# A change to a kernel

A Trainium2 kernel in raw Bass for eight cores. Each change is traced through the code before it is run; then its result is given, and at the end why.

## The inputs

From the reference program:

~~~python
D_MODEL = 1024
BATCH = 8
SEQ = 2048
DEPTH = 1
DEC_BATCH = 128
DEC_SEQ = 1
PAST_LEN = 16384
PAGE_SIZE = 128
POOL_WINDOWS = (2, 4, 8, 16)
N_POOL_GROUPS = len(POOL_WINDOWS)
POOL_WIDTH = D_MODEL // 2
POOL_GROUP = POOL_WIDTH // N_POOL_GROUPS
POOL_STATE = max(POOL_WINDOWS) - 1
GMLP_WIDTH = D_MODEL // 2
N_GMLP_GROUPS = 4
GMLP_GROUP = GMLP_WIDTH // N_GMLP_GROUPS
CHUNK = 128
D_FF = -(-8 * D_MODEL // (3 * 256)) * 256
IN_WIDTH = POOL_WIDTH + 2 * GMLP_WIDTH + 2 * D_MODEL
EPS = 1e-6
kernel_name = "pool_gmlp_gated_hybrid_step"
def setup_inputs(seed: int = 0) -> dict:
    key = jax.random.key(seed)
    ks = jax.random.split(key, 20)
    f32 = jnp.float32
    def nrm(k, shape, scale):
        return jax.random.normal(k, shape, f32) * scale
    def gain(k, shape):
        return 1.0 + 0.02 * jax.random.normal(k, shape, f32)
    return {
        "x_prompt": nrm(ks[0], (BATCH, SEQ, D_MODEL), 1.0),
        "x_sample": nrm(ks[1], (DEC_BATCH, DEC_SEQ, D_MODEL), 1.0),
        "state_pool": nrm(ks[2], (DEPTH, DEC_BATCH, POOL_STATE, POOL_WIDTH), 1.0),
        "w_in": nrm(ks[3], (DEPTH, D_MODEL, IN_WIDTH), D_MODEL ** -0.5),
        "g_mix": gain(ks[4], (DEPTH, D_MODEL)),
        "w_pool": nrm(ks[5], (DEPTH, N_POOL_GROUPS, POOL_GROUP, POOL_GROUP), POOL_GROUP ** -0.5),
        "s_pool": gain(ks[6], (DEPTH, POOL_WIDTH)),
        "w_s": nrm(ks[7], (DEPTH, N_GMLP_GROUPS, CHUNK, CHUNK), CHUNK ** -0.5),
        "b_s": gain(ks[8], (DEPTH, N_GMLP_GROUPS, CHUNK)),
        "g_v": gain(ks[9], (DEPTH, GMLP_WIDTH)),
        "w_pool_out": nrm(ks[10], (DEPTH, POOL_WIDTH, D_MODEL), POOL_WIDTH ** -0.5),
        "w_gmlp_out": nrm(ks[11], (DEPTH, GMLP_WIDTH, D_MODEL), GMLP_WIDTH ** -0.5),
        "w_out": nrm(ks[12], (DEPTH, D_MODEL, D_MODEL), D_MODEL ** -0.5),
        "g_ffn": gain(ks[13], (DEPTH, D_MODEL)),
        "w_gate": nrm(ks[14], (DEPTH, D_MODEL, D_FF), D_MODEL ** -0.5),
        "w_up": nrm(ks[15], (DEPTH, D_MODEL, D_FF), D_MODEL ** -0.5),
        "w_down": nrm(ks[16], (DEPTH, D_FF, D_MODEL), D_FF ** -0.5),
        "g_final": gain(ks[17], (D_MODEL,)),
    }
~~~

## The kernel

This version passes the check below. Parts that the changes do not touch are left out, as marked.

~~~python
import numpy as np
from contextlib import ExitStack
import concourse.bass as bass
import concourse.mybir as mybir
from concourse.bass_utils import run_bass_kernel_spmd
F32 = mybir.dt.float32
F16 = mybir.dt.float16
AF = mybir.ActivationFunctionType
ALU = mybir.AluOpType
D = 1024
DFF = 2816
NF = DFF // 128
SEQ = 2048
NSMP = 16
NCORES = 8
NT = SEQ // 128
# ... lines 17 to 19 left out
HTOK = TOK // 2
NJ = 3
WJ = HTOK // NJ
NXS = 6
# ... lines 24 to 89 left out
    def at(self, name, *key):
        if self.writing:
            return self.sems[OWN_STEP.get(name, name)], self.value[(name,) + key]
        return None, 1
# ... lines 94 to 96 left out
    def transpose(self, **kw):
        return self
    def activation(self, **kw):
        return self
# ... lines 101 to 118 left out
    def wait_ge(self, sem, value):
        return self
def product_list():
    out = []
    steps = [(p, j) for p in range(4) for j in range(NJ)]
    out += [('G', 0, 0), ('G', 1, 0)]
    for i, (p, j) in enumerate(steps):
        nxt = steps[i + 1] if i + 1 < len(steps) else None
        out.append(('M', p, j, 0))
        if nxt:
            out.append(('G', 2 * nxt[0], nxt[1]))
        out.append(('M', p, j, 1))
        if nxt:
            out.append(('G', 2 * nxt[0] + 1, nxt[1]))
    out += [('W', t) for t in WO_ORDER]
    for gi in range(2):
        out += [('F', f, j) for (f, j) in F_ORDER[gi]]
        for i, t in enumerate(PAIRS[gi]):
            out.append(('D', gi, t))
# ... lines 138 to 144 stand in the diff
    + [(7, 2), (8, 2), (7, 0), (8, 0), (9, 2), (9, 0), (7, 1), (8, 1), (9, 1)],
    [(f, j) for f in range(10, 19) for j in range(NJ)]
# ... lines 147 to 149 left out
PROD = product_list()
NP = len(PROD)
INDEX = {p: n for n, p in enumerate(PROD)}
def kind(n):
    return PROD[n][0] if 0 <= n < NP else None
def ring_of(p):
    return p[1] if p[0] == 'G' else 8 + p[1]
# ... lines 157 to 167 left out
def build_nc():
    nc = bass.Bass("TRN2", target_bir_lowering=False, dynamic_dma_scratch_size=4096)
    def din(name, shape):
        return nc.dram_tensor(name, list(shape), F32, kind="ExternalInput").ap()
    def dout(name, shape):
        return nc.dram_tensor(name, list(shape), F32, kind="ExternalOutput").ap()
# ... lines 174 to 183 left out
    xd = nc.dram_tensor("xd", [SEQ, D], F32, kind="Internal").ap()
    st3 = st.rearrange("(b k) c -> b k c", k=15)
    es = ExitStack()
    with es:
        def sb(name, shape, dt):
            return es.enter_context(nc.sbuf_tensor(name, list(shape), dt))
# ... lines 190 to 194 left out
        X = sb("X", [128, NXS + 1, XW], F32)
        Fr = sb("Fr", [128, 4472], F32)
# ... lines 197 to 209 left out
        PS = [es.enter_context(nc.psum_tensor("ps%d" % i, [128, 512], F32)) for i in range(8)]
# ... lines 211 to 246 left out
        hb = [Sx[:, 8 * HTOK + i * 1032:8 * HTOK + i * 1032 + 1024] for i in range(4)]
        hb.append(Fr[:, 3952:3952 + 512].bitcast(F16))
        gffn = Fr[:, 3440:3440 + 512].bitcast(F16)
        gfin = Fr[:, 3440:3440 + 1024]
        zeros = Pr[:, 0, 1408:2048]
        slots = [X[:, i, :] for i in range(NXS + 1)] + [Pr[:, r, :].bitcast(F32) for r in range(12)]
# ... lines 253 to 332 left out
        def width(n):
            return 512 if kind(n) == 'D' else WJ
# ... lines 335 to 343 left out
            return PS[nr3(n)]
        def bank4(n):
# ... lines 346 to 357 stand in the diff
        up, up16, at = S.up, S.up16, S.at
        place = {}
        SEG = [[(0, 128), (128, 128), (256, 256)], [(512, 256), (768, 256)], [(1024, 512)], [(1536, 512)]]
        HBN = {t: i % 5 for i, t in enumerate([0, 1, 2, 3, 4, 5, 6, 7, NT, 8, 9, 10, 11, 12, 13, 14, 15])}
# ... lines 362 to 367 left out
        wo_w = [spare[:, k, :] for k in range(4)] + [mgo[:, k, :] for k in range(3)] \
            + [Fr[:, 3952:3952 + 512].bitcast(F16)]
# ... lines 370 to 381 stand in the diff
        LOADED = [(0, t) for t in (3, 4, 5, 6, 7)] + [(1, t) for t in before[1]]
        BLOCK_FIRST = {}
        for n_, p_ in enumerate(PROD):
# ... lines 385 to 389 left out
        for f_ in range(10):
            for j_ in range(NJ):
                ROW_FIRST[INDEX['F', f_, j_]] = ('x%d' % slot_w[ROW_TILE[f_]], 'x1', ROW_TILE[f_])
# ... lines 393 to 401 left out
        def before4(n):
            m = n - 2
            while m >= 0:
                if kind(m) in ('G', 'M', 'F', 'D'):
                    return FREES4[kind(m)] + (m,)
                m -= 2
            return place['left'][nr4(n)]
        RING_SUMS = {min(RING_LAST[r - 3] + 5, RING_FIRST[r] - 1): r for r in range(3, 30)}
        FF = [INDEX[('F',) + F_ORDER[gi][0]] for gi in range(2)]
        DOWN_AFTER = {8 + 3 + i: (0, 1 + i) for i in range(4)}
        DOWN_AFTER.update({8 + 13 + i: (1, i) for i in range(6)})
        DOWN_SUMS = {FF[0] + 6: (0, 0)}
        for r_, d_ in sorted(DOWN_AFTER.items()):
            n_ = RING_LAST[r_ - 3] + 7
# ... lines 416 to 422 stand in the diff
        def colsum(c, t):
            if c == 'z':
                return ss[:, 4 * 17 + (t > 7):4 * 17 + (t > 7) + 1]
            return ss[:, 4 * NORMS.index(t) + SUMS[c]:4 * NORMS.index(t) + SUMS[c] + 1]
        def colrs(c, t):
            return rs[:, 4 * NORMS.index(t) + SUMS[c]:4 * NORMS.index(t) + SUMS[c] + 1]
        def tensor_program(e):
            left = {}
            def take(b, what, freed):
                if b in left:
                    e.wait_ge(*at(*left[b]))
                left[b] = freed
                place[what] = b
# ... lines 436 to 439 left out
            def chain_of(out, pairs, start=True, stop=True, more=False):
                ins = None
                for i, (l, r) in enumerate(pairs):
                    ins = e.matmul(out=out, lhsT=l, rhs=r, start=(start and i == 0),
                                   stop=(stop and i == len(pairs) - 1), skip_group_check=more)
                return ins
            def transposes(t):
                R = rows_of(t)
                e.wait_ge(*at('hn', t))
                p = take(NORMS.index(t) % 2, ('tr', t), ('h', t))
                pb = p[:, :].bitcast(F16).rearrange("p (k t) -> p k t", k=8)
                ins = None
                for kc in range(8):
                    ins = e.transpose(out=pb[:, kc, :R], in_=hb[HBN[t]][:R, kc * 128:(kc + 1) * 128],
                                      identity=ident_b[:R, :R])
                ins.then_inc(*up('tr', t))
            def a_segment(b, g, s):
                c0, w = SEG[b][s]
                if s == 0:
                    i = 4 * b + g
                    take((2, 3, 5, 6)[i] if b == 0 else 2 + i % 2, ('a', b, g), ('ac', b, g))
                if b == 0 and s == 0:
                    e.wait_ge(*at('w%d' % g, 'a', g))
                e.wait_ge(*at('h', (c0 + w) // 128 - 1))
                out = PS[place['a', b, g]][:, c0 - 512 * b:c0 - 512 * b + w]
                ins = chain_of(out, [(a_w[g][:, k * 128:(k + 1) * 128], hT[:, k, c0:c0 + w]) for k in range(8)])
                if s == len(SEG[b]) - 1:
                    ins.then_inc(*up('a', b, g))
            def v_part(t, j):
# ... lines 469 to 475 left out
                ins = chain_of(PS[place['v', t]][:, :], pairs, start=(j == 0), stop=(j == 3))
                if j == 3:
                    ins.then_inc(*up('v', t))
# ... lines 479 to 483 left out
            def v_tile(t):
                R = rows_of(t)
# ... lines 486 to 488 left out
                chain_of(p[:R, :], pairs).then_inc(*up('v', t))
            def u_tile(b, g):
                p = next_bank(('u', b, g), ('ug', b, g))
                if b == 0:
                    e.wait_ge(*at('w%d' % (8 + g), 'u', g))
                if g == 0:
                    e.wait_ge(*at('h', 4 * b + 3))
                c0 = 512 * b
                chain_of(p[:, :], [(spare[:, g, k * 128:(k + 1) * 128], hT[:, k, c0:c0 + 512]) for k in range(8)]) \
                    .then_inc(*up('u', b, g))
            def spatial(b, g):
                p = next_bank(('sp', b, g), ('sg', b, g))
                if b == 0 and g == 0:
                    e.wait_ge(*at('wst', 3))
                if g == 0:
                    e.wait_ge(*at('vn', 4 * b + 3))
                for j in range(4):
                    ins = e.matmul(out=p[:, j * 128:(j + 1) * 128], lhsT=vtok[:, (4 * b + j) % 8, g * 128:(g + 1) * 128],
                                   rhs=wsT[:, g, :], start=True, stop=True)
                ins.then_inc(*up('sp', b, g))
            def four_by_eight(p, w, *key):
                for g in range(4):
                    ins = chain_of(p[:, g * 16:(g + 1) * 16],
                                   [(w[g][:, k * 128:(k + 1) * 128], hT[:, k, SEQ:TOK]) for k in range(8)])
                ins.then_inc(*up(*key))
# ... lines 514 to 544 left out
            a_segment(1, 0, 0)
            a_segment(1, 1, 0)
# ... lines 547 to 551 left out
            a_segment(1, 0, 1)
            for t in range(4):
                v_part(t, 3)
            a_segment(1, 1, 1)
            ring[0] = 0
            u_tile(0, 0)
            a_segment(1, 2, 0)
# ... lines 559 to 584 stand in the diff
                    e.wait_ge(*at('w%d' % g, 'po', g))
                    e.wait_ge(*at('wpt', g))
                chain_of(next_bank(('wp', i), ('wpc', i))[:, :], [(wpTb[:, g, :], mgo[:, g, h * 512:(h + 1) * 512])]) \
# ... lines 588 to 591 left out
            for g in range(4):
                chain_of(take(2 + g % 2, ('csm', g), ('cs', g))[:, 0:NSMP],
                         [(stb[:120, i, g * 128:(g + 1) * 128], sel[:120, i, g, :]) for i in range(2)]) \
                    .then_inc(*up('csm', g))
            p = take(2, 'atr', ('atc',))
            e.wait_ge(*at('asx'))
# ... lines 598 to 608 stand in the diff
            p = take(3, 'vst', ('ss1',))
            for g in range(4):
                ins = e.transpose(out=p[:, :].bitcast(F16)[:, g * 16:(g + 1) * 16],
                                  in_=vtok[:NSMP, 8, g * 128:(g + 1) * 128], identity=ident_b[:NSMP, :NSMP])
            ins.then_inc(*up('vst'))
# ... lines 614 to 616 left out
            def pool_rows(g):
                e.wait_ge(*at('ac', 3, g))
                e.transpose(out=npp_bank[:15, g * 128:(g + 1) * 128], in_=AB[:, g % 2, 529:544], identity=ident_f) \
                    .then_inc(*up('npt', g))
            a_segment(3, 0, 0)
            a_segment(3, 1, 0)
            pool_rows(0)
            a_segment(3, 2, 0)
# ... lines 625 to 637 stand in the diff
                ch = chunks(n, a, b)
                for i, (l, r) in enumerate(ch):
                    ins = e.matmul(out=bank[:, 0:w], lhsT=l, rhs=r, start=(start and i == 0),
                                   stop=(stop and i == len(ch) - 1), skip_group_check=not start)
                ins.then_inc(*up(name, n))
            def first_step(n):
                p = PROD[n]
                if p[0] in 'GF':
                    if n == RING_FIRST[ring_of(p)]:
                        e.wait_ge(*at('r%da' % (ring_of(p) % 3), ring_of(p)))
                    if n == BLOCK_FIRST[p[0], p[2]]:
                        e.wait_ge(*at('ss', p[0], p[2]))
                elif p[0] == 'M':
                    if p[1] == 0:
                        e.wait_ge(*at('bsum', p[2], p[3]))
                    if p[2] == 0:
                        e.wait_ge(*at('mw', p[1], p[3]))
                else:
                    if n == DOWN_FIRST[p[1]]:
                        e.wait_ge(*at('dw', p[1], down_rows(p[1])[0] // 2 - 1))
                    e.wait_ge(*at('ps', n))
                take(nr1(n), 'b1', FREES1[kind(n)] + (n,))
                block(n, 'A11', 'B11', bank1(n), 'P1')
            def sample_products(n, lists):
                p = take(nr1(n), 'b1', ('sad' if PROD[n] == ('S', 1) else 'sam', n))
                for dd in range(8):
                    ins = chain_of(p[:, dd * 16:(dd + 1) * 16], lists(dd))
                ins.then_inc(*up('P1', n))
            def sample_back(n):
                e.wait_ge(*at('sad' if PROD[n][0] == 'S' else 'sam', n))
                for h in range(2):
                    p = take(nr3(n) if h == 0 else nr1(n), 'back', ('back', n, h))
                    for q in range(4):
                        dd = 4 * h + q
                        ins = e.transpose(out=p[:NSMP, q * 128:(q + 1) * 128], in_=samT[:, dd * 16:(dd + 1) * 16],
                                          identity=ident_f)
                    ins.then_inc(*up('bk', n, h))
            def w_half(n, h, bank):
# ... lines 676 to 685 stand in the diff
                            e.wait_ge(*at(*WO_LOAD[i]))
                    if PROD[n][1] in W_NEEDS:
                        e.wait_ge(*at('mg', 3, W_NEEDS[PROD[n][1]]))
# ... lines 689 to 694 left out
                elif k == 'S':
# ... lines 696 to 698 left out
                    def lists(dd):
                        c = slice(dd * 128, (dd + 1) * 128)
                        if dd < 4:
                            return [(down_raw(nf, r)[:, c], Pr[:, r, SEQ:TOK]) for r in range(nf)]
# ... lines 703 to 708 stand in the diff
                if k2 in ('G', 'M', 'F', 'D'):
                    if k2 == 'D':
                        e.wait_ge(*at('ps4', n - 2))
                    e.wait_ge(*at('v22' if k2 == 'D' else 'd22', n - 2))
# ... lines 713 to 725 stand in the diff
                    p = PROD[n]
                    if p[0] in 'GF' and n == RING_FIRST[ring_of(p)]:
                        e.wait_ge(*at('rsum', ring_of(p)))
                    e.wait_ge(*at('cp1', n))
                    left[nr4(n)] = FREES4[k] + (n,)
                    block(n, 'S2', 'T2', bank1(n), 'U2', start=False)
                if k1 in ('G', 'M', 'F', 'D'):
                    e.wait_ge(*at('vu3' if k1 == 'D' else 'cp3', n - 1))
                    block(n - 1, 'A22', 'T4', bank1(n - 1), 'P4', start=False)
                if k in ('G', 'M', 'F', 'D'):
                    take(nr3(n), 'b3', FREES3[k] + (n,))
                    block(n, 'S1', 'T1', bank3(n), 'P5')
                elif k == 'W' and PROD[n][1] < NT:
                    take(nr3(n), 'b3', ('whi', n))
                    w_half(n, 1, bank3(n))
        def scalar_program(e):
            def copy(out, a, *key):
                e.activation(out=out, in_=a, func=AF.Copy).then_inc(*up(*key))
            last_square = []
            def square(src, n, scale, total, *key):
# ... lines 746 to 748 left out
                R = src.shape[0]
                e.activation(out=junk[:R, 0:n], in_=src, func=AF.Square, scale=scale, accum_out=total).then_inc(*up(*key))
            def square_x(t):
                R = rows_of(t)
# ... lines 753 to 762 left out
            def gelu_v(t):
                R = rows_of(t)
# ... lines 765 to 770 left out
            def square_v(t):
                R = rows_of(t)
# ... lines 773 to 782 left out
            def gelu_u(b, g):
                e.wait_ge(*at('u', b, g))
                if 4 * b + g >= 2:
                    e.wait_ge(*at(*(('sgs',) if (b, g) == (3, 0) else ('sg', b if g >= 2 else b - 1, (g - 2) % 4))))
                e.activation(out=Fb[:, 2 + g % 2, 0:512], in_=PS[place['u', b, g]][:, :], func=AF.Gelu_apprx_tanh) \
                    .then_inc(*up('ug', b, g))
            def fold(i):
                g, h = i // 2, i % 2
                e.wait_ge(*at('wp', i))
                e.activation(out=Wp[:, g, h * 512:(h + 1) * 512], in_=PS[place['wp', i]][:, :], func=AF.Copy,
                             scale=0.5 if g == 0 else 1.0).then_inc(*up('wpc', i))
            def table(func, *key):
                e.activation(out=tmp16[0:1, 8:16], in_=mhalf[0:1, 0:1].to_broadcast([1, 8]), func=func).then_inc(*up(*key))
# ... lines 796 to 881 left out
            e.wait_ge(*at('sg', 2, 2))
            e.activation(out=Fb[:, 2, 0:64], in_=PS[place['us']][:, 0:64], func=AF.Gelu_apprx_tanh).then_inc(*up('usg'))
# ... lines 884 to 898 left out
            keep_a(3, 3)
            gelu_u(3, 0)
# ... lines 901 to 908 stand in the diff
                copy(bank4(n)[:, 0:width(n)], bank1(n)[:, 0:width(n)], 'cp1', n)
            def second_copy(n):
                e.wait_ge(*at('U2', n))
                if n >= 3 and kind(n - 3) in ('G', 'M', 'F'):
                    e.wait_ge(*at(AFTER_T2[kind(n - 3)], n - 3))
                copy(t2s[n % 3], bank1(n)[:, 0:WJ], 'cp2', n)
            def third_copy(n):
# ... lines 916 to 921 stand in the diff
                h = gates_of(p[1] // 2, p[2], p[1] % 2) if p[0] == 'G' else ffn_h(n)
                f = AF.Sigmoid if p[0] == 'G' else AF.Silu
                if q == 0 and p[0] == 'G':
# ... lines 925 to 929 left out
                if q == 0 and p[0] == 'F' and kind(n - 2) == 'F':
                    e.wait_ge(*at('f1', n - 2))
                if q == 2 and p[0] == 'F' and kind(n - 2) == 'F':
# ... lines 933 to 946 left out
            def square_w(n):
                t = PROD[n][1]
                R = rows_of(t)
                if n == W_FIRST:
                    e.wait_ge(*at('mg', 3, 2))
                e.wait_ge(*at(*(('whi', n) if t < NT else ('back', n, 1))))
                square(slots[slot_w[t]][:R, 0:D + 1], D + 1, 1.0 / 32.0, colsum('w', t)[:R], 'sqw', t)
            def scale_w(n):
# ... lines 955 to 964 stand in the diff
                square(slots[slot_y(t)][:R, 0:D + 1], D + 1, 1.0 / 32.0, colsum('y', t)[:R], 'sqy', t)
# ... lines 966 to 979 stand in the diff
                    gate(n - 2, 1)
                if k in ('G', 'M', 'F'):
                    second_copy(n)
                if k1 == 'G':
                    gate(n - 1, 3)
                if k1 in ('G', 'F'):
# ... lines 986 to 999 stand in the diff
                    copy(hT[:, :, SEQ:TOK], pb[:, :, :NSMP], 'h2', NT)
                if n in SAMPLES and PROD[n] != ('S', 1):
                    e.wait_ge(*at('P1', n))
                    copy(samT[:, :], bank1(n)[:, 0:128], 'sam', n)
                if k2 == 'D' and PROD[n - 2][1] == 1:
                    t = PROD[n - 2][2]
                    e.wait_ge(*at('v12', n - 2))
                    if n - 2 < NP - 1:
# ... lines 1008 to 1010 left out
                if k1 == 'D' and PROD[n - 1][1] == 1:
                    t = PROD[n - 1][2]
                    if n - 1 < NP - 1:
# ... lines 1014 to 1028 left out
        def vector_program(e):
            def tt(out, a, b, op, *key):
                e.tensor_tensor(out=out, in0=a, in1=b, op=op).then_inc(*up(*key))
            def stt(out, a, s, b, op0, op1, *key):
                e.scalar_tensor_tensor(out=out, in0=a, scalar=s, in1=b, op0=op0, op1=op1).then_inc(*up(*key))
            def ts(out, a, s, *key):
                e.tensor_scalar(out=out, in0=a, scalar1=s, scalar2=None, op0=ALU.mult, op1=ALU.bypass).then_inc(*up(*key))
            def scale_rows(t):
                R = rows_of(t)
# ... lines 1038 to 1041 left out
            def norm_weight(t):
                R = rows_of(t)
# ... lines 1044 to 1118 left out
            def merge_sums(p, q):
# ... lines 1120 to 1123 left out
                if p >= 2:
                    e.wait_ge(*at('P3', INDEX['M', p - 2, 2, 1]))
# ... lines 1126 to 1139 left out
            e.tensor_copy(out=bs_repf, in_=PS[place['spr']][:, :]).then_inc(*up('bs'))
# ... lines 1141 to 1229 left out
            e.tensor_copy(out=vtok[:NSMP, 8, :], in_=vo).then_inc(*up('vos'))
# ... lines 1231 to 1321 left out
            def merge(p, j):
                n = INDEX['M', p, j, 1]
                e.wait_ge(*at('m12', n))
                if (p, j) == (0, 0):
                    e.wait_ge(*at('q3'))
                if (p, j) == (1, 0):
                    e.wait_ge(*at('q1'))
                for l in range(2):
                    h = gates_of(p, j, l)
                    for i in range(2):
                        tt(merged[:, 2 * p + l, blk(j)[i]], h[2 * i], h[2 * i + 1], ALU.add,
                           *(('mg', p, j) if l + i == 2 else ('mgs', p, j, l, i)))
            def eps_column(t):
                R = rows_of(t)
                if t in W_FREE:
                    e.wait_ge(*at(*W_FREE[t]))
                e.memset(slots[slot_w[t]][:R, D:D + 1], 32.0 * EPS ** 0.5).then_inc(*up('eps', t))
            def w_rows(n):
                t = PROD[n][1]
                xv = slots[slot_w[t]]
                e.wait_ge(*at('x%d' % slot_w[t], 'w', t))
# ... lines 1343 to 1346 left out
            def w_weight(n):
                t = PROD[n][1]
                R = rows_of(t)
# ... lines 1350 to 1356 stand in the diff
                    if h == 0 and PROD[n][0] == 'W':
                        e.wait_ge(*at('x%d' % NXS, 'w', NT))
                    e.wait_ge(*at('bk', n, h))
                    tt(xv, xv, (bank3(n) if h == 0 else bank1(n))[:NSMP, :], ALU.add, 'back', n, h)
            def ffn_sums(j):
                for t in BLOCK_TILES[j]:
                    e.wait_ge(*at(*(('t%d' % HB2[t], 'w', t) if t < NT else ('h2', NT))))
# ... lines 1364 to 1369 left out
                tt(A['S4'], A['A12'], A['S2'], ALU.subtract, 'ss', 'F', j)
# ... lines 1371 to 1375 left out
            def pair_sums(n):
                p = PROD[n]
                A = down_parts(p[1], p[2])
                if p[1] == 0 and p[2] == 1:
                    e.wait_ge(*at('hg', 15))
                tt(A['S1'], A['A21'], A['A22'], ALU.add, 'ps1', n)
                e.wait_ge(*at('ps1', n))
                tt(A['S2'], A['S1'], A['A11'], ALU.subtract, 'ps2', n)
                tt(A['S3'], A['A11'], A['A21'], ALU.subtract, 'ps', n)
# ... lines 1385 to 1395 left out
            def sample_operands(gi):
# ... lines 1397 to 1399 left out
                if gi == 1:
                    e.wait_ge(*at('P1', INDEX['S', 0]))
                tt(sneg[:, 0, 0:hh, :], a1, a2, ALU.add, 'sns', gi)
                ts(sneg[:, 1, 0:hh, :], a1, -1.0, 'sn', gi)
            def normed(t, half=None):
                xv = slots[slot_y(t)]
                R = rows_of(t)
                c = slice(0, D) if half is None else (lo, hi)[half]
                key = ('y', t) if half is None else ('y', t, half)
                if t == PAIRS[1][0] + 8:
                    e.wait_ge(*at('c6'))
                stt(xv[:R, c], xv[:R, c], colrs('y', t)[:R], gfin[:R, c], ALU.mult, ALU.mult, *key)
            for n in range(NP + 3):
                k, k1, k2 = kind(n), kind(n - 1), kind(n - 2)
                if k2 == 'F':
                    up21(n - 2)
                if k2 == 'M':
                    gated21(n - 2)
                if k1 == 'D':
                    e.wait_ge(*at('U3', n - 1))
                    xa, xb = down_x(n - 1)
                    e.wait_ge(*at('v22', n - 1))
# ... lines 1422 to 1429 stand in the diff
                    onto(xa[:, hi], bank3(n - 2), 'v12', n - 2)
                if n - 2 in BACKS and k2 == 'S':
# ... lines 1432 to 1450 stand in the diff
                    onto(xa[:, lo], bank4(n - 1), 'v11', n - 1)
                if k == 'D':
                    xa, xb = down_x(n)
                    if PROD[n][1:] in LOADED:
                        for t in (PROD[n][2], PROD[n][2] + 8):
# ... lines 1456 to 1469 stand in the diff
                    onto(xb[:, hi], bank3(n), 'v22', n)
                if k == 'S' and PROD[n][1] == 1:
                    e.wait_ge(*at('P1', n))
                    tt(samT[:, :], samT[:, :], bank1(n)[:, 0:128], ALU.add, 'sad', n)
# ... lines 1474 to 1483 stand in the diff
                        e.wait_ge(*at('sqy', t, 1))
                        tt(colsum('y', t), colsum('y', t), colsum('z', t), ALU.add, 'sum2', t)
                    for t in (PROD[NP - 1][2] + 8, PROD[NP - 1][2]):
# ... lines 1487 to 1494 stand in the diff
                    ring_sums(RING_SUMS[n])
                if n in DOWN_SUMS:
# ... lines 1497 to 1499 left out
                for p in (2, 3):
                    for q in range(2):
                        if n == INDEX['M', p - 1, 0, 0] + 1 + q:
                            merge_sums(p, q)
                if n == W_FIRST - 1:
                    for t in WO_ORDER[0:4]:
                        eps_column(t)
                if W_FIRST < n < W_FIRST + 6:
                    for t in WO_ORDER[4 + 3 * (n - W_FIRST - 1):7 + 3 * (n - W_FIRST - 1)]:
# ... lines 1509 to 1512 left out
        def sync_program(e):
            def load_x(t, slot, src, *key):
                R = rows_of(t)
                e.dma_start(out=slots[slot][:R, 0:D], in_=src).then_inc(*up16('x%d' % slot, *key))
            def load_first(t):
                load_x(t, slot_a[t], xp[t * 128:(t + 1) * 128, :] if t < NT else xs[:, :], 'first', t)
            def crossbar(t, h, *key):
                e.dma_start_transpose(out=hT[:, :, t * 128:t * 128 + 128], in_=hb[h][:, :]).then_inc(*up16('t%d' % h, *key))
            def load_w(t):
                load_x(t, slot_w[t], xp[t * 128:(t + 1) * 128, :] if t < NT else xs[:, :], 'w', t)
            def store_x1(t):
                e.dma_start(out=xd[t * 128:(t + 1) * 128, :], in_=slots[slot_w[t]][:, 0:D]) \
                    .then_inc(*up16('x%d' % slot_w[t], 'x1', t))
            def pass_load(gi, t):
                for tt in (t, t + 8):
                    s = slot_d[gi][tt]
                    load_x(tt, s, xd[tt * 128:(tt + 1) * 128, :], 'pass', gi, tt)
            for t in (0, 1, 2, 3, 4, 5, NT):
                load_first(t)
            for t in range(6, 10):
                e.wait_ge(*at('hn', t - NXS))
# ... lines 1534 to 1536 left out
            for t in range(10, 16):
                e.wait_ge(*at('hn', t - NXS))
                load_first(t)
            e.wait_ge(*at('w10', 'u', 2))
            e.dma_start(out=gv[:NSMP, :], in_=cst[:NSMP, C_GV:C_GV + 512]).then_inc(*up16('c2'))
# ... lines 1542 to 1547 left out
            e.dma_start(out=nps[:, 14, :], in_=nout[:NSMP, :]).then_inc(*up16('q2'))
# ... lines 1549 to 1551 left out
            e.dma_start(out=nvs[:, :], in_=stb[:NSMP, 1, :]).then_inc(*up16('q3'))
# ... lines 1553 to 1555 left out
            for t in WO_ORDER[0:9]:
                if t in W_FREE:
                    e.wait_ge(*at(*W_FREE[t]))
                if t == NT:
                    e.wait_ge(*at('mg', 3, 2))
# ... lines 1561 to 1567 stand in the diff
                    e.wait_ge(*at('hg', t))
                    crossbar(t, HB2[t], 'w', t)
                if 3 <= i <= 10:
                    b = WO_ORDER[i - 1]
                    e.wait_ge(*at(*(('t%d' % HB2[b], 'w', b) if b < NT else ('h2', NT))))
                    load_w(WO_ORDER[i + 6])
                if 8 <= i <= 10:
                    b = WO_ORDER[i - 1]
                    e.wait_ge(*at('t%d' % HB2[b], 'w', b))
                    store_x1(b)
                if i == len(WO_ORDER) - 2:
                    e.wait_ge(*at('P5', INDEX['W', 15]))
                    for tt in (3, 11):
                        e.wait_ge(*at('x%d' % slot_w[tt], 'x1', tt))
                    pass_load(0, 3)
            e.wait_ge(*at('t%d' % HB2[15], 'w', 15))
            for t in WO_ORDER[10:]:
                store_x1(t)
            for t in PAIRS[0]:
# ... lines 1587 to 1589 left out
                for tt, key in ((t + 8, ('v21', n)), (t, ('v12', n))):
                    e.wait_ge(*at(*key))
                    s = slot_d[0][tt]
                    e.dma_start(out=xd[tt * 128:(tt + 1) * 128, :], in_=slots[s][:, 0:D]).then_inc(*up16('x%d' % s, 'x2', tt))
                for q in before[0]:
                    if before[0][q] == t:
                        for tt in (t, t + 8):
                            e.wait_ge(*at('x%d' % slot_d[0][tt], 'x2', tt))
                        for tt in (q, q + 8):
                            e.wait_ge(*at('x%d' % slot_w[tt], 'x1', tt))
                        pass_load(0, q)
            e.wait_ge(*at('P3', INDEX['D', 0, 7]))
            e.dma_start(out=gfin, in_=cst[:, C_GN:C_GN + 1024]).then_inc(*up16('c6'))
            for t in PAIRS[1]:
                if t == 1:
                    e.wait_ge(*at('y', NT))
                    e.dma_start(out=ys[:, :], in_=slots[NXS][:NSMP, 0:D]).then_inc(*up16('o%d' % NXS, NT))
                if t == PAIRS[1][-1]:
                    for tt in (t + 8, t):
                        e.wait_ge(*at('y', tt, 0))
# ... lines 1610 to 1626 stand in the diff
        def gpsimd_program(e):
            def load(u, ap, name, *key):
                e.dma_start(out=ap, in_=wpk[UIDX[u], :, :]).then_inc(*up16(name, *key))
            def power(square, what, t, R, c):
                e.wait_ge(*at(*square))
                e.tensor_tensor(out=colrs(c, t)[:R], in0=colsum(c, t)[:R], in1=mhalf[:R, 0:1], op=ALU.pow).then_inc(*up(what, t))
# ... lines 1633 to 1638 left out
            def py(t):
                power(('sqy', t), 'py', t, rows_of(t), 'y')
# ... lines 1641 to 1667 left out
            e.dma_start(out=gffn, in_=cst[:, C_GF:C_GF + 1024]).then_inc(*up16('c5'))
# ... lines 1669 to 1685 left out
            for n in range(NP + 3):
                for r in range(3, 30):
# ... lines 1688 to 1691 left out
                    if n == RING_LAST[r - 3] + 2:
                        e.wait_ge(*at('P3', n - 2))
                        load(u[1], Rg[:, r % 3, 1024:2048], 'r%db' % (r % 3), r)
                        if r in DOWN_AFTER:
# ... lines 1696 to 1698 left out
                            if gi == 1 and i == 0:
                                e.wait_ge(*at('P3', INDEX['D', 0, 7]))
                            for j in (i, i + nf // 2):
                                load(('wd', row[j]), down_raw(nf, j), 'd%d' % i, gi, j)
                for p in range(3):
                    if n == INDEX['M', p, 2, 1] + 3:
                        e.wait_ge(*at('P3', n - 3))
                        load(('wo', 4 + p), mgo[:, p, :], 'w%d' % p, 'wo', 4 + p)
                if n == W_FIRST + 17:
                    nf, row = down_rows(0)
                    e.wait_ge(*at('P5', n - 1))
                    for j in (0, nf // 2):
# ... lines 1711 to 1717 stand in the diff
                if kind(n - 1) == 'D' and PROD[n - 1][1] == 1 and n - 1 < NP - 1:
                    py(PROD[n - 1][2] + 8)
                if n - 2 in BACKS and kind(n - 2) == 'S':
                    py(NT)
            for t in (PROD[NP - 1][2] + 8, PROD[NP - 1][2]):
                power(('sum2', t), 'py', t, 128, 'y')
# ... lines 1724 to 1726 left out
        S.restart({name: es.enter_context(nc.semaphore(name)) for name in S.total})
# ... lines 1728 to 1839 left out
~~~

## The check

Each version is built for the chip and then run in the instruction-level simulator with its race detector on. The run must end, and the outputs must be finite and agree with the reference within bounds. A version can fail by a data race, a semaphore race, a deadlock, NaN or inf, wrong values, a read of memory that it has not written, or a refusal by the build. The simulator fills memory that was never written with NaN and refuses most reads of bytes that still belong to an earlier tile.

## Change 1, to the kernel above

~~~diff
--- before.py
+++ after.py
@@ -138,7 +138,7 @@
             if i == 5:
                 out.append(('S', gi))
     return out
-WO_ORDER = [0, 1, 9, 8, 2, 10, NT, 3, 11, 4, 12, 5, 13, 6, 14, 7, 15]
+WO_ORDER = [0, 1, 9, 2, 10, 8, NT, 3, 11, 4, 12, 5, 13, 6, 14, 7, 15]
 F_ORDER = [
     [(0, 0), (1, 0), (2, 0), (0, 1), (1, 1), (0, 2), (1, 2), (2, 1), (2, 2)]
     + [(f, j) for f in range(3, 7) for j in range(NJ)]
@@ -346,12 +346,12 @@
             return PS[nr4(n)]
         slot_a = {t: t % NXS for t in range(NT)}
         slot_a[NT] = NXS
-        slot_w = {0: 0, 1: 1, 9: 2, 8: 3, 2: 4, 10: 5, NT: NXS}
+        slot_w = {0: 0, 1: 1, 9: 2, 2: 3, 10: 4, 8: 5, NT: NXS}
         for i, t in enumerate([3, 11, 4, 12, 5, 13, 6, 14, 7, 15]):
             slot_w[t] = NXS + 1 + i
         slot_d = [dict(slot_w), {}]
-        slot_d[0].update({3: 17, 11: 18, 4: 3, 12: 0, 5: 2, 13: 1, 6: 4, 14: 5, 7: 3, 15: 0})
-        slot_d[1] = {7: 3, 15: 0, 6: 4, 14: 5, 5: 2, 13: 1, 4: 3, 12: 0, 3: 4, 11: 5, 2: 2, 10: 1, 1: 3, 9: 0, 0: 4, 8: 5}
+        slot_d[0].update({3: 17, 11: 18, 4: 5, 12: 0, 5: 2, 13: 1, 6: 4, 14: 3, 7: 0, 15: 5})
+        slot_d[1] = {7: 0, 15: 5, 6: 4, 14: 3, 5: 2, 13: 1, 4: 5, 12: 0, 3: 3, 11: 4, 2: 1, 10: 2, 1: 0, 9: 5, 0: 4, 8: 3}
         before = [{4: 0, 5: 1, 6: 2, 7: 4}, {4: 7, 3: 6, 2: 5, 1: 4, 0: 3}]
         HELD = (5, 6, 7)
         S = Marks()
@@ -370,12 +370,15 @@
         WO_LOAD = [('w%d' % (8 + k), 'wo', k) for k in range(4)] + [('w%d' % k, 'wo', 4 + k) for k in range(3)] \
             + [('w4', 'wo', 7)]
         W_FIRST = INDEX['W', WO_ORDER[0]]
-        HB2 = {t: i % 4 for i, t in enumerate(WO_ORDER)}
-        W_NEEDS = {0: 0, 8: 2}
+        W_TILES = [t for t in WO_ORDER if t < NT]
+        HB2 = {t: i % 4 for i, t in enumerate(W_TILES)}
+        hb_sample = Fr[:, 0:512].bitcast(F16)
+        W_LAST = INDEX['W', WO_ORDER[-1]]
+        W_NEEDS = {0: 0, 2: 1, 8: 2}
         M_END = {(j, q): ('P3', INDEX['M', 3, j, q]) for j in range(NJ) for q in range(2)}
-        W_FREE = {0: M_END[0, 1], 1: M_END[0, 1], 9: M_END[1, 1], 8: M_END[1, 1], 2: M_END[2, 1], 10: M_END[2, 1],
+        W_FREE = {0: M_END[0, 1], 1: M_END[0, 1], 9: M_END[1, 1], 2: M_END[1, 1], 10: M_END[2, 1], 8: M_END[2, 1],
                   3: M_END[2, 1], NT: ('mg', 3, 2)}
-        NT_AGAIN = INDEX['W', NT] + 5
+        NT_AGAIN = INDEX['W', NT] + 6
         BACKS = (INDEX['W', NT], INDEX['S', 1])
         SAMPLES = (INDEX['W', NT], INDEX['S', 0], INDEX['S', 1])
         DOWN_FIRST = [INDEX['D', gi, PAIRS[gi][0]] for gi in range(2)]
@@ -416,7 +419,7 @@
             while n_ in RING_SUMS or n_ in DOWN_SUMS:
                 n_ += 1
             DOWN_SUMS[n_] = d_
-        FFN_SUMS = [W_FIRST + 10, W_FIRST + 16, FF[0] + 3]
+        FFN_SUMS = [W_FIRST + 10, W_FIRST + 16, FF[0] + 4]
         def slot_y(t):
             return slot_d[1][t] if t < NT else NXS
         SUMS = {'x': 0, 'v': 1, 'w': 2, 'y': 3}
@@ -559,26 +562,34 @@
             a_segment(1, 2, 1)
             u_tile(0, 1)
             a_segment(1, 3, 0)
+            spatial(0, 0)
+            spatial(0, 1)
             u_tile(0, 2)
             a_segment(1, 3, 1)
             u_tile(0, 3)
-            for g in range(4):
-                spatial(0, g)
             transposes(8)
             transposes(9)
+            spatial(0, 2)
+            spatial(0, 3)
             for t in (4, 5, 6):
                 v_tile(t)
             transposes(10)
             transposes(11)
             v_tile(7)
-            for g in range(4):
-                u_tile(1, g)
-            for g in range(4):
-                spatial(1, g)
+            u_tile(1, 0)
+            u_tile(1, 1)
+            spatial(1, 0)
+            spatial(1, 1)
+            a_segment(2, 0, 0)
+            u_tile(1, 2)
+            u_tile(1, 3)
             four_by_eight(next_bank('as', ('asx',)), a_w, 'as')
-            for g in range(4):
-                a_segment(2, g, 0)
+            a_segment(2, 1, 0)
+            spatial(1, 2)
+            spatial(1, 3)
             v_tile(8)
+            a_segment(2, 2, 0)
+            a_segment(2, 3, 0)
             for i in range(8):
                 g, h = i // 2, i % 2
                 if h == 0:
@@ -598,11 +609,13 @@
             for g in range(4):
                 ins = e.transpose(out=p[:NSMP, g * 128:(g + 1) * 128], in_=aTs[:, g, :], identity=ident_f)
             ins.then_inc(*up('atr'))
-            for g in range(3):
-                u_tile(2, g)
-            for g in range(3):
-                spatial(2, g)
+            u_tile(2, 0)
+            u_tile(2, 1)
+            spatial(2, 0)
+            spatial(2, 1)
+            u_tile(2, 2)
             u_tile(2, 3)
+            spatial(2, 2)
             spatial(2, 3)
             four_by_eight(next_bank('us', ('usg',)), [spare[:, g, :] for g in range(4)], 'us')
             e.wait_ge(*at('vos'))
@@ -625,13 +638,6 @@
             pool_rows(1)
             a_segment(3, 3, 0)
             pool_rows(2)
-            u_tile(3, 0)
-            pool_rows(3)
-            spatial(3, 0)
-            for g in range(1, 4):
-                u_tile(3, g)
-                spatial(3, g)
-            place['left'] = dict(left)
             def block(n, a, b, bank, name, start=True, stop=True):
                 ins = None
                 w = width(n)
@@ -676,10 +682,22 @@
                 t = PROD[n][1]
                 chain_of(bank[:, :], [(merged[:, k, t * 128:(t + 1) * 128], wo_w[k][:, h * 512:(h + 1) * 512])
                                       for k in range(8)]).then_inc(*up('P1' if h == 0 else 'P5', n))
+            u_tile(3, 0)
+            pool_rows(3)
+            u_tile(3, 1)
+            spatial(3, 0)
+            spatial(3, 1)
+            u_tile(3, 2)
+            first_step(0)
+            u_tile(3, 3)
+            spatial(3, 2)
+            spatial(3, 3)
+            place['left'] = dict(left)
             for n in range(NP + 2):
                 k, k1, k2 = kind(n), kind(n - 1), kind(n - 2)
                 if k in ('G', 'M', 'F', 'D'):
-                    first_step(n)
+                    if n not in (0, W_LAST + 1):
+                        first_step(n)
                 elif k == 'W':
                     if n == W_FIRST:
                         for i in range(8):
@@ -703,6 +721,8 @@
                         return [(down_raw(nf, i + hh)[:, c], sneg[:, 0, i, :]) for i in range(hh)] \
                             + [(down_raw(nf, i)[:, c], sneg[:, 1, i, :]) for i in range(hh)]
                     sample_products(n, lists)
+                if n == W_LAST:
+                    first_step(n + 1)
                 if k1 in ('G', 'M', 'F', 'D'):
                     e.wait_ge(*at('vu2' if k1 == 'D' else 'cp2', n - 1))
                     block(n - 1, 'S3', 'T3', bank1(n - 1), 'U3', start=False)
@@ -713,13 +733,15 @@
                     block(n - 2, 'S4', 'B22', bank3(n - 2), 'P3', start=False)
                 if k1 in ('G', 'M', 'F', 'D'):
                     block(n - 1, 'A12', 'B21', bank4(n - 1), 'P2', start=False)
-                elif n - 1 in BACKS:
+                elif n - 1 in BACKS and k1 == 'S':
                     sample_back(n - 1)
+                elif n - 2 in BACKS and k2 == 'W':
+                    sample_back(n - 2)
                 elif n == NT_AGAIN:
                     e.wait_ge(*at('hg', NT))
                     pb = take(nr1(n + 1), 'h2', ('h2', NT))[:, :].bitcast(F16).rearrange("p (k t) -> p k t", k=8)
                     for kc in range(8):
-                        ins = e.transpose(out=pb[:, kc, :NSMP], in_=hb[HB2[NT]][:NSMP, kc * 128:(kc + 1) * 128],
+                        ins = e.transpose(out=pb[:, kc, :NSMP], in_=hb_sample[:NSMP, kc * 128:(kc + 1) * 128],
                                           identity=ident_b[:NSMP, :NSMP])
                     ins.then_inc(*up('tr2'))
                 if k in ('G', 'M', 'F', 'D'):
@@ -901,8 +923,8 @@
             e.wait_ge(*at('npt', 3))
             e.wait_ge(*at('q2'))
             copy(nout[:15, :], PS[place['npp']][:15, :], 'nppc')
-            for g in range(1, 4):
-                gelu_u(3, g)
+            gelu_u(3, 1)
+            gelu_u(3, 2)
             def first_copy(n):
                 e.wait_ge(*at('P1', n))
                 e.wait_ge(*at(*before4(n)))
@@ -916,6 +938,8 @@
                 e.wait_ge(*at('U3', n))
                 if n >= 3 and kind(n - 3) in ('G', 'M', 'F'):
                     e.wait_ge(*at(AFTER_T3[kind(n - 3)], n - 3))
+                if n < 2:
+                    e.wait_ge(*at('sg', 3, 2 + n))
                 copy(t3s[n % 3], bank1(n)[:, 0:WJ], 'cp3', n)
             def gate(n, q):
                 p = PROD[n]
@@ -955,10 +979,10 @@
                 t = PROD[n][1]
                 R = rows_of(t)
                 e.wait_ge(*at('pw', t))
-                if n - W_FIRST >= 4:
-                    b = PROD[n - 4][1]
-                    e.wait_ge(*at(*(('t%d' % HB2[b], 'w', b) if b < NT else ('tr2',))))
-                e.activation(out=hb[HB2[t]][:R, :], in_=slots[slot_w[t]][:R, 0:D], func=AF.Copy, scale=colrs('w', t)[:R]) \
+                if t < NT and W_TILES.index(t) >= 4:
+                    b = W_TILES[W_TILES.index(t) - 4]
+                    e.wait_ge(*at('t%d' % HB2[b], 'w', b))
+                e.activation(out=(hb[HB2[t]] if t < NT else hb_sample)[:R, :], in_=slots[slot_w[t]][:R, 0:D], func=AF.Copy, scale=colrs('w', t)[:R]) \
                     .then_inc(*up('sw', t))
             def square_y(t):
                 R = rows_of(t)
@@ -966,14 +990,17 @@
             def square_half(t, h):
                 c = slice(0, 512) if h == 0 else slice(512, D + 1)
                 square(slots[slot_y(t)][:, c], c.stop - c.start, 1.0 / 32.0, colsum('yz'[h], t), 'sqy', t, h)
+            first_copy(0)
+            gelu_u(3, 3)
+            table(AF.Sigmoid, 'table1')
             for n in range(NP + 3):
                 k, k1, k2 = kind(n), kind(n - 1), kind(n - 2)
-                if k in ('G', 'M', 'F', 'D'):
+                if k in ('G', 'M', 'F', 'D') and n not in (0, W_LAST + 1):
                     first_copy(n)
-                if n == 0:
-                    table(AF.Sigmoid, 'table1')
                 if k1 in ('G', 'M', 'F'):
                     third_copy(n - 1)
+                if n == W_LAST + 2:
+                    scale_w(W_LAST)
                 if k1 in ('G', 'F'):
                     gate(n - 1, 0)
                 if k2 == 'G':
@@ -986,14 +1013,17 @@
                     gate(n - 1, 2)
                 if n == W_FIRST:
                     table(AF.Silu, 'table2')
-                if k2 == 'W' and PROD[n - 2][1] != NT:
+                if k2 == 'W' and PROD[n - 2][1] != NT and n <= W_LAST:
                     scale_w(n - 2)
-                if kind(n - 4) == 'W' and PROD[n - 4][1] == NT:
-                    scale_w(n - 4)
+                if kind(n - 5) == 'W' and PROD[n - 5][1] == NT:
+                    scale_w(n - 5)
                 if k1 == 'W' and PROD[n - 1][1] != NT:
                     square_w(n - 1)
-                if kind(n - 3) == 'W' and PROD[n - 3][1] == NT:
-                    square_w(n - 3)
+                if kind(n - 4) == 'W' and PROD[n - 4][1] == NT:
+                    square_w(n - 4)
+                if n == W_LAST:
+                    first_copy(n + 1)
+                    scale_w(n - 1)
                 if n == NT_AGAIN:
                     e.wait_ge(*at('tr2'))
                     pb = bank1(n + 1)[:, :].bitcast(F16).rearrange("p (k t) -> p k t", k=8)
@@ -1350,7 +1380,8 @@
                 if n == W_FIRST:
                     e.wait_ge(*at('c5'))
                 e.wait_ge(*at('sw', t))
-                tt(hb[HB2[t]][:R, :], hb[HB2[t]][:R, :], gffn[:R, :], ALU.mult, 'hg', t)
+                h = hb[HB2[t]] if t < NT else hb_sample
+                tt(h[:R, :], h[:R, :], gffn[:R, :], ALU.mult, 'hg', t)
             def back_rows(n):
                 for h in range(2):
                     xv = X[:NSMP, NXS, h * 512:(h + 1) * 512]
@@ -1422,8 +1453,6 @@
                     onto(xb[:, hi], bank1(n - 1), 'vu3', n - 1)
                 if k2 in ('G', 'M', 'F'):
                     add12(n - 2)
-                    if k2 == 'M' and PROD[n - 2][3] == 1:
-                        merge(PROD[n - 2][1], PROD[n - 2][2])
                 if k2 == 'D':
                     xa, xb = down_x(n - 2)
                     e.wait_ge(*at('P3', n - 2))
@@ -1432,19 +1461,27 @@
                     back_rows(n - 2)
                 if k == 'D':
                     pair_last_sum(n)
+                if kind(n + 1) == 'D':
+                    pair_sums(n + 1)
+                if k2 == 'D' and PROD[n - 2][1] == 1 and n - 2 < NP - 1:
+                    t = PROD[n - 2][2] + 8
+                    e.wait_ge(*at('py', t))
+                    normed(t)
                 if k1 == 'M':
                     gated11(n - 1)
                 if k1 in ('G', 'M', 'F'):
                     add22(n - 1)
+                if k2 == 'M' and PROD[n - 2][3] == 1:
+                    merge(PROD[n - 2][1], PROD[n - 2][2])
                 if k1 == 'W':
                     if PROD[n - 1][1] != NT:
                         w_rows(n - 1)
-                if n - 2 in BACKS and k2 == 'W':
-                    back_rows(n - 2)
+                if n - 3 in BACKS and kind(n - 3) == 'W':
+                    back_rows(n - 3)
                 if k2 == 'W' and PROD[n - 2][1] != NT:
                     w_weight(n - 2)
-                if kind(n - 4) == 'W' and PROD[n - 4][1] == NT:
-                    w_weight(n - 4)
+                if kind(n - 5) == 'W' and PROD[n - 5][1] == NT:
+                    w_weight(n - 5)
                 if k1 == 'D':
                     xa, xb = down_x(n - 1)
                     e.wait_ge(*at('P2', n - 1))
@@ -1456,14 +1493,14 @@
                             e.wait_ge(*at('x%d' % slot_d[PROD[n][1]][t], 'pass', PROD[n][1], t))
                     e.wait_ge(*at('U2', n))
                     onto(xa[:, hi], bank1(n), 'vu2', n)
+                if k2 == 'D' and PROD[n - 2][1] == 1 and n - 2 < NP - 1:
+                    t = PROD[n - 2][2]
+                    e.wait_ge(*at('py', t))
+                    normed(t)
                 if k1 == 'D':
                     xa, xb = down_x(n - 1)
                     e.wait_ge(*at('P4', n - 1))
                     onto(xb[:, lo], bank1(n - 1), 'v21', n - 1)
-                if k2 == 'D' and PROD[n - 2][1] == 1 and n - 2 < NP - 1:
-                    t = PROD[n - 2][2] + 8
-                    e.wait_ge(*at('py', t))
-                    normed(t)
                 if k == 'D':
                     xa, xb = down_x(n)
                     e.wait_ge(*at('P5', n))
@@ -1474,10 +1511,6 @@
                 if n - 3 in BACKS and kind(n - 3) == 'S':
                     e.wait_ge(*at('py', NT))
                     normed(NT)
-                if k2 == 'D' and PROD[n - 2][1] == 1 and n - 2 < NP - 1:
-                    t = PROD[n - 2][2]
-                    e.wait_ge(*at('py', t))
-                    normed(t)
                 if n == NP + 1:
                     for t in (PROD[NP - 1][2] + 8, PROD[NP - 1][2]):
                         e.wait_ge(*at('sqy', t, 0))
@@ -1487,8 +1520,6 @@
                         e.wait_ge(*at('py', t))
                         normed(t, 0)
                         normed(t, 1)
-                if kind(n + 1) == 'D':
-                    pair_sums(n + 1)
                 if kind(n + 1) == 'S':
                     sample_operands(PROD[n + 1][1])
                 if n in RING_SUMS:
@@ -1561,7 +1592,7 @@
                 if t == 3:
                     e.wait_ge(*at('hg', WO_ORDER[0]))
                     crossbar(WO_ORDER[0], HB2[WO_ORDER[0]], 'w', WO_ORDER[0])
-                    e.wait_ge(*at('x%d' % slot_w[10], 'w', 10))
+                    e.wait_ge(*at('x%d' % slot_w[8], 'w', 8))
                 load_w(t)
             for i, t in enumerate(WO_ORDER):
                 if i and t < NT:
@@ -1610,17 +1641,16 @@
                         e.dma_start(out=yp[tt * 128:(tt + 1) * 128, 0:512], in_=slots[slot_y(tt)][:, 0:512]) \
                             .then_inc(*up16('oh', tt))
                     continue
+                later = [q for q in before[1] if before[1][q] == t]
                 for tt in (t + 8, t):
                     e.wait_ge(*at('y', tt))
                     e.dma_start(out=yp[tt * 128:(tt + 1) * 128, :], in_=slots[slot_y(tt)][:, 0:D]) \
                         .then_inc(*up16('o%d' % slot_y(tt), tt))
-                for q in before[1]:
-                    if before[1][q] == t:
-                        for tt in (t, t + 8):
-                            e.wait_ge(*at('o%d' % slot_y(tt), tt))
-                        for tt in (q, q + 8):
-                            e.wait_ge(*at('x%d' % slot_d[0][tt], 'x2', tt))
-                        pass_load(1, q)
+                    for q in later:
+                        e.wait_ge(*at('o%d' % slot_y(tt), tt))
+                        qq = q if slot_y(q) == slot_y(tt) else q + 8
+                        e.wait_ge(*at('x%d' % slot_d[0][qq], 'x2', qq))
+                        load_x(qq, slot_y(qq), xd[qq * 128:(qq + 1) * 128, :], 'pass', 1, qq)
             for name in sorted(S.end):
                 if name[0] in 'oq':
                     e.wait_ge(S.sems[name], S.end[name])
@@ -1711,7 +1741,7 @@
                         load(('wd', row[j]), down_raw(nf, j), 'd0', 0, j)
                 if kind(n - 1) == 'W' and PROD[n - 1][1] != NT:
                     pw(PROD[n - 1][1])
-                if kind(n - 3) == 'W' and PROD[n - 3][1] == NT:
+                if kind(n - 4) == 'W' and PROD[n - 4][1] == NT:
                     pw(NT)
                 if kind(n - 2) == 'D' and PROD[n - 2][1] == 1 and n - 2 < NP - 1:
                     py(PROD[n - 2][2])
~~~

### Trace

1. Hunks in order.
- `WO_ORDER`, `slot_w` and `slot_d` move tile 8 to position 5 and renumber slots.
- `HB2` goes over `W_TILES`, `hb_sample = Fr[:, 0:512]` is new, and `W_NEEDS`, `W_FREE`, `NT_AGAIN` and `FFN_SUMS` change.
- Tensor: `u_tile`, `spatial` and `a_segment` are interleaved; `first_step(0)` and `first_step(W_LAST + 1)` are hoisted; the sample's `sample_back` for its `W` product comes one trip later.
- Scalar: `first_copy(0)` goes before `gelu_u(3, 3)`; `third_copy` gains a wait for n < 2; `scale_w` and `square_w` shift.
- Vector: `merge`, `pair_sums`, `normed` and `back_rows` move.
- Sync: the pass-1 reload is split per slot. GpSimd: `pw(NT)` is one trip later.

2. Are the merged columns ready for each output tile? By the inputs, TOK is 2064, so HTOK is 1032 and WJ is 344. Tiles 0, 1 and 9 lie in block 0. Tile 2 is tokens 256-383 and needs block 1, which `2: 1` supplies. Tile 10 is 248-375 of the upper half, also blocks 0 and 1. Tile 8 is 1024-1151: eight columns of block 2 in the lower half, hence `8: 2`. Tiles 3 onward follow it in order.

3. Do the slots agree? `W_FREE` by slot: 0 and 1 after `M_END[0, 1]`, 2 and 3 after `M_END[1, 1]`, 4 and 5 after `M_END[2, 1]`, as before. Pass 0: after 0/8 (slots 0, 5) come 4:5 and 12:0; after 1/9 (1, 2) come 5:2 and 13:1; after 2/10 (3, 4) come 6:4 and 14:3; after 4/12 come 7:0 and 15:5. Pass 1: 4 takes {5, 0} of 15/7; 3:3 and 11:4 take those of 14/6; 2:1 and 10:2 take those of 13/5; 1:0 and 9:5 follow 4/12; 0:4 and 8:3 follow 3/11. Every set matches.

4. Does the split reload choose the right tile? For t = 7, tt = 15 has slot 5 and `slot_y(4)` is 5, so qq = 4. Then tt = 7 has slot 0, so qq = 12. Each load waits for its slot's `o` store and its own `x2` store. The key `'pass', 1, qq` is the one the vector loop waits for.

5. Does the sample path deadlock? Count positions from W_FIRST; NT is 6. The tensor transposes back at 8, `back_rows` runs at 9, `square_w(NT)` and `pw(NT)` at 10, `scale_w` and `w_weight` at 11, and `tr2` and `h2` at 12. Sync at i = 7 issues crossbar(3), then waits for `h2` before later crossbars. Scalar up to trip 12 scales positions up to 10. Position 10 is `W_TILES` index 9, which waits for index 5, tile 8, whose crossbar went at i = 5. Trip 14 wants index 7, tile 11, issued after `h2`. Loads through `WO_ORDER[12]` went before the stall. No cycle here.

6. A bank cycle inside that path? `sample_back(n0)` at trip n0+2 takes `nr3(n0)`, and `w_half(n0 + 2, 1, ...)` takes `nr3(n0 + 2)` afterwards. On the vector engine `w_rows(n0 + 2)` comes before `back_rows(n0)`. If nr3 had period 2, the high half would wait for `back`, which stands behind `w_rows` (`square_w` waits for `whi`). `before4` steps by 2, so nr4 has period 2. The other six of eight banks serve nr1 and nr3. A bank of nr1 lives from `P1` to `P4` of the next trip, which favours three for it and leaves three for nr3. With period 3 there is no cycle. The definitions are left out, so this stays a risk.

7. Does scalar deadlock at `first_copy(0)` before `gelu_u(3, 3)`? It waits for `P1` of 0 and for `place['left'][nr4(0)]`. That would cycle if the bank last held u(3,3) or sp(3,3). Evidence comes from the seeding: cp1 writes bank4, and A12·B21 then has start=False. The Trainium skill's PSUM page says scalar writes set no bits, and a matmul with `first_mm` clears the whole bank's bits. `spatial` has four start=True products, so only columns 384-511 keep their bits. A seeded 344-column block on such a bank would be overwritten. In the passing code the last u and sp calls alternated, so two adjacent ring banks could not both have served as nr4. Banks 2 and 3, last filled by full-width `a_segment(3, 2, 0)` and `(3, 3, 0)`, fit. Then both the wait and the bits are independent of the reordering.

8. What about that seed at W_LAST+1? No printed W line takes bank4, and `before4` walks back to the last product of the same parity. The bits persist.

9. `third_copy(0)` and `(1)` can write t3s while Fb rows 2 and 3 still hold gelu output. The new wait `sg, 3, 2 + n` covers rows 2 and 3, since `gelu_u` writes `2 + g % 2` for g = 2 and 3. Where t2s lies is not printed.

10. Spatial (0,0) is now earlier: does it have its inputs? It still waits for `vn` 3 and `wst` 3, and v 0 to 3 finished with `v_part(t, 3)` before it. For `gelu_u(b, g)`, g = 2 waits for `sg` of g = 0, and spatial(b, 0) now precedes u(b, 2). For b = 1, spatial(1, 0) with `vn` 7 follows `v_tile(7)`. For b = 2, spatial(2, 0) and (2, 1) precede u(2, 2). No inversion on these printed paths.

11. W_LAST. `first_step(W_LAST + 1)` needs block sums 0 (position 10: tiles 0, 1, 2, 8, 9, 10, all crossed over) and a ring load. The main loops skip n = 0 and W_LAST+1 in both `first_step` and `first_copy`, so nothing is doubled. `scale_w(7)` runs at W_LAST and its later trip is barred by `n <= W_LAST`; `scale_w(15)` runs at W_LAST+2, and `w_weight(15)` is in the same vector trip. Its add22 needs `P5` and `cp3` of W_LAST+1, and `third_copy` stands before `scale_w(15)` on the scalar engine. `ffn_sums(2)` at FF+4 precedes the wait of (0,2) at FF+5.

12. `hb_sample` is written at position 11, after `mg, 3, 2`, and read by `tr2` at 12. It holds 16 rows of 1024 fp16, exactly 512 words. Whether `ffn_sums(0)` at position 10 writes Fr[0:512] is not printed. Moving `merge` behind add22 keeps its `m12` wait. The gates' reuse wait is left out.

13. `pair_sums(n + 1)` now runs before the v11, vu2 and v22 adds, and `normed` sits between adds. Only `pair_sums`'s waits, and `py`, which needs v12 and v21 of the earlier trip, and for tile 15 `c6`, precede them. Tensor's `ps` wait is met sooner.

14. Weighing. Slots, hb rotation, reload matching and the hoisted guards close on printed lines. The riskiest new access is `first_copy(0)` ahead of the last gelu; `before4(0)` closes it if nr4 is banks 2 and 3, as the seeding implies. What remains are the nr3 period (deadlock) and Fr overlap (race), both resting on unseen lines. The forecast is a pass.

Verdict before the run: it passes the check (chance of passing: 69 in 100).

### Result

The version passed the check.

## Why change 1 passed

A near version failed with a data race:

~~~text
RaceCondition: Single-core race (core 0)
WRITE(Fr) without proper synchronization with prior op READ(Fr) which is DVE instruction #205, but this WRITE is only synchronized with DVE instructions through #203.
Prior Instruction I-3216 : DVE TensorTensor out=[dt.float16@Pr_set+13920:[[24768, 128], [1, 512]]] in=[dt.float32@Fr_set+1032:[[4472, 128], [1, 512]], dt.float32@ps4_set:[[512, 128], [1, 512]]] op=AluOpType.mult  update:S[sg]++1
Current Instruction I-964 : ACT Activation out=[dt.float32@Fr_set+1032:[[4472, 128], [1, 344]]] in=[dt.float32@ps6_set:[[512, 128], [1, 344]], 0, 1, 0] func=ActivationFunctionType.Copy  update:S[cp3]++1
~~~

From that version to this one:

~~~diff
--- before.py
+++ after.py
@@ -939,4 +939,6 @@
                 if n >= 3 and kind(n - 3) in ('G', 'M', 'F'):
                     e.wait_ge(*at(AFTER_T3[kind(n - 3)], n - 3))
+                if n < 2:
+                    e.wait_ge(*at('sg', 3, 2 + n))
                 copy(t3s[n % 3], bank1(n)[:, 0:WJ], 'cp3', n)
             def gate(n, q):
~~~

The most fragile place is the hand-over of `Fr` from the last spatial products to the first projections. The change hoists `first_step(0)` above the last spatial calls and puts `first_copy(0)` before `gelu_u(3, 3)`. `third_copy(0)` and `third_copy(1)` still follow `gelu_u(3, 3)` in the Scalar engine's order. Both copies write into `Fr`, where `gelu_u` leaves `Fb[:, 2 + g % 2, 0:512]` for the Vector multiply that increments `sg`.

`e.wait_ge(*at('sg', 3, 2 + n))` for `n < 2` keeps that right. The near version differs by this wait alone. Its message names a Scalar Copy with `cp3`, writing 344 columns at `Fr_set+1032`, ordered only through DVE #203, while DVE #205, which updates `sg`, reads 512 columns from that start. The pair is likely `third_copy(0)` against the multiply of `sg, 3, 2`. The second wait, for `sg, 3, 3`, has no message of its own; a version without only that wait was not run.

The rule comes from code and message: a write needs a wait that covers the last read of those bytes by another engine. The passing kernel's `third_copy` had no such wait. There a bank wait on `sg` in `take` likely covered the read of `sg, 3, 2`; the bank choice is not printed.

On a chip. No chip run of this version is shown, and a pass in the simulator leaves that open.

The trace in hindsight. The forecast was right. Step 9 decided it: it tied `sg, 3, 2 + n` to the rows `gelu_u` writes. Step 14 nevertheless ranked `first_copy(0)` as "the riskiest new access"; the near version's fault is on `cp3`.

Step 13 is false in "`py`, which needs v12 and v21 of the earlier trip": `v12` of `n - 2` is issued in the same Vector trip as `normed`, above it. The order still holds.

Steps 6 and 7 guessed the banks of nr3 and nr4, and steps 8, 12 and 13 lean on left-out lines. The pass settles, in the simulator, that no nr3 cycle or Fr overlap was reported.

To carry over. When the first products of a new phase are hoisted above the last work of the old one, list each scratch region both phases share and find, for its first new write, a wait covering the last old read on the other engine.
